# A change to a kernel

A Trainium2 kernel in raw Bass. Each change is traced through the code before it is run; then its result is given, and at the end why.

## The inputs

From the reference program:

~~~python
D_MODEL = 1024
BATCH = 1
SEQ = 1024
DEPTH = 1
D_MIX = D_MODEL
DIFF_WIDTH = D_MIX // 2
DIFF_HEADS = 4
DIFF_QK_DIM = 64
DIFF_V_DIM = DIFF_WIDTH // DIFF_HEADS
NSA_WIDTH = D_MIX - DIFF_WIDTH
NSA_HEADS = 8
NSA_HEAD_DIM = NSA_WIDTH // NSA_HEADS
NSA_KV_HEADS = 2
NSA_GROUP = NSA_HEADS // NSA_KV_HEADS
CMP_BLOCK = 32
CMP_STRIDE = 16
CMP_HIDDEN = 256
SEL_BLOCK = 64
SEL_TOPK = 8
N_LOCAL_BLOCKS = 2
FORCE_BONUS = 1000.0
WINDOW = 512
Q_BLOCK = 128
SEL_Q_BLOCK = 32
RMS_EPS = 1e-6
NEG_BIG = -1e30
COL_DIFF_Q = DIFF_HEADS * 2 * DIFF_QK_DIM
COL_DIFF_K = DIFF_HEADS * 2 * DIFF_QK_DIM
COL_DIFF_V = DIFF_WIDTH
COL_DIFF_Z = DIFF_WIDTH
COL_NSA_Q = NSA_WIDTH
COL_NSA_KV = 6 * NSA_KV_HEADS * NSA_HEAD_DIM
COL_NSA_Z = NSA_WIDTH
COL_NSA_GATE = 3 * NSA_HEADS
IN_COLS = COL_DIFF_Q + COL_DIFF_K + COL_DIFF_V + COL_DIFF_Z + COL_NSA_Q + COL_NSA_KV + COL_NSA_Z + COL_NSA_GATE
D_SSM = D_MODEL
SSM_HEAD_DIM = 64
SSM_HEADS = D_SSM // SSM_HEAD_DIM
SSM_GROUPS = 2
def setup_inputs(seed=0):
    out = dict(first_inputs(seed))
    for name, value in second_inputs(seed + 1).items():
        if name != "x":
            out[name + "_2"] = value
    return out
def setup_inputs(seed=0):
    import zlib
    import numpy as np
    out = dict(_drawn_inputs(seed))
    spreads = {}
    factors = {'norm_g': 2.929,
     'diff_q_norm_g': 5.6,
     'diff_k_norm_g': 7.11,
     'diff_lambda_q1': 64.0,
     'diff_lambda_k2': 3.408,
     'diff_subln_g': 17.455,
     'nsa_q_norm_g': 8.0,
     'nsa_k_norm_g': 8.0,
     'cmp_pos': 4.133,
     'cmp_b1': 8.0,
     'conv_b_2': 105.2,
     'd_skip_2': 200.0,
     'attn_sink_2': 62.125,
     'norm_mix_pre_2': 6.099,
     'a_log_2': 3.181,
     'ssm_norm_2': 29.694,
     'norm_mix_post_2': 22.71,
     'norm_mlp_pre_2': 22.489,
     'norm_mlp_post_2': 26.641}
    for name, (base, spread) in spreads.items():
        noise = np.random.default_rng([zlib.crc32(name.encode()), seed]).standard_normal(out[name].shape)
        drawn = base * np.exp(spread * noise) if base else spread * noise
        out[name] = __import__('jax').numpy.asarray(drawn.astype(out[name].dtype))
    for name, factor in factors.items():
        out[name] = (out[name] * factor).astype(out[name].dtype)
    return out
~~~

## The kernel

This version passes the check below. Parts that the changes do not touch are left out, as marked.

~~~python
import math
from contextlib import ExitStack
import concourse.bass as bass
from concourse import mybir
F32 = mybir.dt.float32
F32R = mybir.dt.float32r
BF16 = mybir.dt.bfloat16
I32 = mybir.dt.int32
ALU = mybir.AluOpType
ACT = mybir.ActivationFunctionType
AX_X = mybir.AxisListType.X
P = 128
SEQ = 1024
DM = 1024
NT = SEQ // P
# ... lines 16 to 33 left out
SSM_HEADS = 16
# ... lines 35 to 46 left out
class Mem:
# ... lines 48 to 51 left out
    def at(self, name, kb, shape, dtype):
        self.n += 1
        return self.nc.alloc_sbuf_tensor_at(f"{name}_{self.n}", shape, dtype,
                                            offset=ARENA + CONST_KB * KB + int(kb * KB))
# ... lines 56 to 58 left out
    def const(self, name, shape, dtype):
        size = 4
        for s in shape[1:]:
            size *= s
        if dtype == BF16:
            size //= 2
        t = self.nc.alloc_sbuf_tensor_at(name, shape, dtype, offset=self.const_at)
        self.const_at += (size + 31) // 32 * 32
        assert self.const_at <= ARENA + CONST_KB * KB, name
        return t
# ... lines 69 to 71 left out
    def link(self, ins):
        ins.then_inc(self.sem, 1)
        self.n += 1
        self.eng.wait_ge(self.sem, self.n)
def f32(ap):
    return ap.bitcast(F32)
def constants_stage(nc, sem, mem, a, S):
    C = {}
# ... lines 80 to 82 left out
    mem.kept = mem.const_at
# ... lines 84 to 124 left out
def transposed_stage(nc, sem, name, ident, n_cols, t_hi, t_lo, rowbuf, prep, psum, load=None, act_prep=None,
# ... lines 126 to 129 left out
    with nc.Block() as block:
# ... lines 131 to 135 left out
        def _(dve):
            ch = Chain(dve, dve_chain)
            def lo(t):
                for h in range(halves):
# ... lines 140 to 142 left out
                    nc.vector.tensor_tensor(t_lo[:, k:k + 4, t * P:(t + 1) * P],
                                            psum[u % 8][:].rearrange("p (k q) -> p k q", k=4),
                                            f32(t_hi[:, k:k + 4, t * P:(t + 1) * P]),
                                            ALU.subtract).then_inc(lo_done, 1)
# ... lines 147 to 167 left out
        def _(act):
            if act_prep:
                act_prep(act)
            for u in range(NT * halves):
# ... lines 172 to 174 left out
                nc.scalar.activation(t_hi[:, k:k + 4, t * P:(t + 1) * P],
                                     psum[u % 8][:].rearrange("p (k q) -> p k q", k=4),
                                     ACT.Copy).then_inc(hi_done, 1)
# ... lines 178 to 188 left out
def gemm_stage(nc, sem, name, mem, ring_kb, jobs, psum, pool_jobs=None, load_more=None):
# ... lines 190 to 224 left out
    with nc.Block() as block:
# ... lines 226 to 241 left out
        def _(act):
# ... lines 243 to 249 left out
            for n, (j, k) in enumerate(steps):
# ... lines 251 to 253 left out
                nc.scalar.activation(whi[n % RING][:, w_slice(n)], raw[n % RAW][:, w_slice(n)],
                                     ACT.Copy).then_inc(hi_ready, 1)
# ... lines 256 to 259 left out
        def _(dve):
# ... lines 261 to 269 left out
            for n, (j, k) in enumerate(steps):
# ... lines 271 to 273 left out
                nc.vector.tensor_tensor(wlo[n % RING][:, w_slice(n)], raw[n % RAW][:, w_slice(n)],
                                        f32(whi[n % RING][:, w_slice(n)]), ALU.subtract).then_inc(lo_ready, 1)
# ... lines 276 to 279 left out
        def _(pe):
            last_user = {}
            for n, (j, k) in enumerate(steps):
# ... lines 283 to 289 left out
                for aa in range(job.n_acc):
                    bank = aa % 8
# ... lines 292 to 314 left out
    def __init__(self, run, on=lambda a: True):
        self.run, self.on = run, on
# ... lines 317 to 326 left out
def params1_stage(nc, sem, mem, a, C):
# ... lines 328 to 343 left out
    with nc.Block() as block:
# ... lines 345 to 379 left out
        def _(dve):
# ... lines 381 to 390 left out
            for i in range(2):
                nc.vector.tensor_tensor_reduce(out=junk[:, i, :], in0=raw[:, 6 + 2 * i, :], in1=raw[:, 7 + 2 * i, :],
                                               scale=1.0, scalar=0.0, op0=ALU.mult, op1=ALU.add,
# ... lines 394 to 400 left out
        def _(act):
            act.wait_ge(dve_s, 20)
            nc.scalar.activation(C["lam"][:, 2:4], C["lam"][:, 0:2], ACT.Exp).then_inc(act_s, 1)
# ... lines 404 to 406 left out
def heads_stage(nc, sem, name, mem, C, items, stage_kb, tmp_kb, psum):
# ... lines 408 to 416 left out
    chain, scaled = sem(name + "_chain"), sem(name + "_scaled")
    seq = [(t, n) for t in range(NT) for n in range(len(items))]
    col = [sum(i.nm for i in items[:n]) for n in range(len(items))]
    banks, bank_end = [], []
# ... lines 421 to 450 left out
    with nc.Block() as block:
        @block.scalar
        def _(act):
# ... lines 454 to 459 left out
            nc.scalar.activation(rstd[:], ssq[:], ACT.Sqrt, scale=1.0 / HD, bias=C["eps"][:]).then_inc(root_ready, 1)
            def evacuate(s):
                for b in range(bank_end[s - 1] if s else 0, bank_end[s]):
                    if b % 2 == 0:
                        act.wait_ge(tr_ready, b + 1)
                        for cols, dst, k in dests(b):
                            nc.scalar.activation(dst, psum[b % 8][:, cols].rearrange("p (m q) -> p m q", m=k),
                                                 ACT.Copy).then_inc(act_ev, 1)
            for s, (t, n) in enumerate(seq):
# ... lines 469 to 473 left out
                for dup in range(2 if it.key else 1):
                    nc.scalar.activation(stage(s)[:, :, 0, dup, :], src, ACT.Copy).then_inc(hi_ready, 1)
# ... lines 476 to 484 left out
        def _(pool):
            for s, (t, n) in enumerate(seq):
                it = items[n]
                if s == 0:
                    pool.wait_ge(chain, 1)
# ... lines 490 to 496 left out
        def _(dve):
# ... lines 498 to 506 left out
            def lo(s):
# ... lines 508 to 511 left out
                for dup in range(2 if it.key else 1):
                    nc.vector.tensor_tensor(stage(s)[:, :, 1, dup, :], src,
                                            f32(stage(s)[:, :, 0, dup, :]), ALU.subtract).then_inc(st_ready, 1)
# ... lines 515 to 546 left out
def compress_stage(nc, sem, mem, a, C, rows, kcT_hi, kcT_lo, vbd, psum):
# ... lines 548 to 565 left out
    zero_s, kv_s, chain, act_c, tk = sem("c_zero"), sem("c_kv"), sem("c_chain"), sem("c_actc"), sem("c_tk")
# ... lines 567 to 570 left out
    with nc.Block() as block:
# ... lines 572 to 637 left out
        def _(act):
            for t in range(NT):
                act.wait_ge(tr_s, t + 1)
                for x in range(2):
                    dst, src = spread_args(0, t, x)
                    nc.scalar.activation(dst, src, ACT.Copy).then_inc(aev, 1)
            act.wait_ge(chain, 1)
            act.wait_ge(zero_s, 4)
            for x in range(2):
                for j in range(2):
                    act.wait_ge(h_s, 1 + 2 * x + j)
                    for c in range(2):
                        nc.scalar.activation(hid[x][j][:, :, c, 0:N_CMP],
                                             psum[2 * x + j][:, 0:2 * N_CMP].rearrange("p (v c) -> p v c", v=2),
                                             ACT.Silu, bias=pos_sb[:, x, j:j + 1]).then_inc(hid_s, 1)
            act.wait_ge(chain, 4)
            nc.scalar.activation(kss[:, 2:4], kss[:, 0:2], ACT.Sqrt, scale=1.0 / HD, bias=C["eps"][:]).then_inc(act_c, 1)
        @block.tensor
        def _(pe):
# ... lines 657 to 691 left out
            pe.wait_ge(chain, 11)
# ... lines 693 to 698 left out
def cmp_stage(nc, sem, mem, C, qT, kcT_hi, kcT_lo, vbd, gates, o_nsa, selT, psum, kb):
# ... lines 700 to 707 left out
    t_ready, pT_ready, o_ready, chain = sem("cm_t"), sem("cm_pT"), sem("cm_o"), sem("cm_chain")
    sel_ready, selt_ready, selt_done, o_done = sem("cm_sel"), sem("cm_selt"), sem("cm_seltd"), sem("cm_od")
    one = sem("cm_one")
    with nc.Block() as block:
# ... lines 712 to 753 left out
        def _(act):
            for t in range(NT):
                act.wait_ge(e_in, t + 1)
                nc.scalar.activation(sc[t % B][:], sc[t % B][:], ACT.Exp).then_inc(e_out, 1)
# ... lines 758 to 761 left out
        def _(dve):
            ch = Chain(dve, chain)
            m8 = [P, NSA_HEADS, 64]
            def front(t):
# ... lines 766 to 773 left out
                nc.vector.tensor_tensor(x[:], x[:], s[:, 0, :].unsqueeze(2).to_broadcast(m8),
                                        ALU.subtract).then_inc(e_in, 1)
# ... lines 776 to 827 left out
        self.t, self.q, self.k_hi, self.k_lo, self.k0, self.table, self.scale = t, q, k_hi, k_lo, k0, table, scale
# ... lines 829 to 831 left out
def attention_stage(nc, sem, name, mem, C, units, maps, psum2, psum, x_kb, pt_kb, stat_kb, store=None,
# ... lines 833 to 837 left out
    s_ready, m_ready, e_ready = sem(name + "_s"), sem(name + "_m"), sem(name + "_e")
    p_ready, t_ready, aev, dev = sem(name + "_p"), sem(name + "_t"), sem(name + "_aev"), sem(name + "_dev")
    o_ready, o_done, chain = sem(name + "_o"), sem(name + "_od"), sem(name + "_chain")
# ... lines 841 to 849 left out
    bank, freed, user, b = [], [], {}, 0
    for s in range(n_s):
        two = units[s // maps].n > 512
# ... lines 853 to 877 left out
    with nc.Block() as block:
# ... lines 879 to 883 left out
        def _(pe):
# ... lines 885 to 899 left out
            def transposes(u):
                pe.wait_ge(p_ready if maps == 2 else e_ready, u + 1)
# ... lines 902 to 931 left out
        def _(act):
            def copy(dst, src):
                return nc.scalar.activation(dst, src, ACT.Copy)
            for u in range(len(units)):
                for s in issue[u] if ahead > 2 else range(u * maps, (u + 1) * maps):
                    un = units[s // maps]
                    act.wait_ge(m_ready, s + 1)
                    nc.scalar.activation(x[s % XR][:, 0:un.n], x[s % XR][:, 0:un.n], ACT.Exp,
                                         bias=st[:, s % 16, 1:2],
                                         accum_out=st[:, s % 16, 2:3]).then_inc(e_ready, 1)
                    if un.sink is not None:
                        nc.scalar.activation(st[:, s % 16, 6:7], un.sink, ACT.Exp,
                                             bias=st[:, s % 16, 1:2]).then_inc(sink_ready, 1)
# ... lines 945 to 952 left out
        def _(dve):
# ... lines 954 to 966 left out
            def weights(u):
# ... lines 968 to 970 left out
                dve.wait_ge(e_ready, s + maps)
# ... lines 972 to 1018 left out
def norm_transposed(nc, sem, name, mem, C, src, t_hi, t_lo, psum, kb, load, loaded):
# ... lines 1020 to 1023 left out
    def act_prep(act):
# ... lines 1025 to 1030 left out
        nc.scalar.activation(stat[:, 1, :], stat[:, 0, :], ACT.Sqrt, scale=1.0 / DM,
                             bias=C["eps"][:]).then_inc(root_s, 1)
# ... lines 1033 to 1040 left out
class Weights:
    IN = 8
    def __init__(self, nc, sem, mem, name):
        self.nc, self.mem, self.name = nc, mem, name
# ... lines 1045 to 1051 left out
        if kb not in self.slots:
# ... lines 1053 to 1061 left out
        for src, kb, needs in steps:
# ... lines 1063 to 1087 left out
    def high(self, act, n):
        c = slice(0, self.width[n])
        act.wait_ge(self.w_in[n % self.IN], self.arrived[n])
        self.nc.scalar.activation(self.hi[n][:, c], self.raw[n][:, c], ACT.Copy).then_inc(self.hi_ready, 1)
# ... lines 1092 to 1096 left out
    def done(self, ins, j, k, last_acc):
        if k == self.nk[j] - 1:
            ins.then_inc(self.acc, 1)
        elif last_acc:
            ins.then_inc(self.used, 1)
    def rows(self, j, k, A, ka, tok, out, last_acc):
# ... lines 1103 to 1105 left out
        for i, (l, r) in enumerate(pairs):
            ins = self.nc.tensor.matmul(out, l, r[:, c], start=k == 0 and i == 0, stop=k == self.nk[j] - 1 and i == 2)
        self.done(ins, j, k, last_acc)
    def cols(self, j, k, A, ka, c, tok, out, last_acc):
# ... lines 1110 to 1112 left out
        for i, (l, r) in enumerate(pairs):
            ins = self.nc.tensor.matmul(out, l[:, col], r, start=k == 0 and i == 0, stop=k == self.nk[j] - 1 and i == 2)
        self.done(ins, j, k, last_acc)
def tile(t):
    return slice(t * P, (t + 1) * P)
# ... lines 1118 to 1139 left out
    psum = [big[:, 512 * i:512 * (i + 1)] for i in range(8)]
# ... lines 1141 to 1235 left out
def mix1_qkv_stage(nc, sem, mem, a, C, o_diff, o_nsa, scr_z, x1_dram, big, T, D):
    psum = [big[:, 512 * i:512 * (i + 1)] for i in range(8)]
# ... lines 1238 to 1240 left out
    H2 = 2 * SSM_HEADS
# ... lines 1242 to 1249 left out
    def v_and_dt(k):
        rows = slice(k * P, (k + 1) * P)
# ... lines 1252 to 1261 left out
    JK = w.job(8, [(keys_twice(k), first_slots[(k + 1) % KT], w.release(JQ[1], k)) for k in range(KT)])
    zt = [mem.at("pz", 49 + 4 * i, [P, DM], F32) for i in range(2)]
    row = [mem.at("prow", 73 + 4 * i, [P, DM], F32) for i in range(2)]
# ... lines 1265 to 1271 stand in the diff
    z_in, x_in = [sem(f"p_zin{i}") for i in range(2)], [sem(f"p_xin{i}") for i in range(XR)]
    zs, o_sq, o_sum, o_root, o_rec, r_done = sem("p_zs"), sem("p_osq"), sem("p_osum"), sem("p_oroot"), sem("p_orec"), \
        sem("p_row")
# ... lines 1275 to 1284 left out
    with nc.Block() as block:
        @block.sync
        def _(sp):
# ... lines 1288 to 1291 left out
            def load_x(i):
                c, t = divmod(i, NT)
# ... lines 1294 to 1327 left out
        def _(pool):
# ... lines 1329 to 1342 left out
            ch.link(nc.gpsimd.memset(hot[:], 0.0))
            for mask, fill in ((C["tri"], 0.0), (trineg, MASKED)):
                for d, sign in ((0, 1), (1, -1)):
                    ch.link(nc.gpsimd.affine_select(out=mask[:, d, :], in_=mask[:, d, :], compare_op=ALU.is_ge,
                                                    fill=fill, base=0, pattern=[[sign, P]], channel_multiplier=-sign))
            for d, r in ((0, P - 1), (1, 0)):
# ... lines 1349 to 1355 stand in the diff
            ch.link(nc.gpsimd.tensor_copy(C["hot"][:], hot[:]))
            ch.link(nc.gpsimd.tensor_copy(C["identr"][:], C["ident"][:]))
            ch.link(nc.gpsimd.tensor_copy(C["trinegr"][:], trineg[:]))
            pool.wait_ge(n_act, 1)
            ch.link(nc.gpsimd.tensor_scalar(C["nA"][:], C["nA"][:], -1.0, None, ALU.mult))
        @block.scalar
        def _(act):
# ... lines 1363 to 1366 left out
            def head_roots(t):
                act.wait_ge(o_sum, t + 1)
                nc.scalar.activation(st[:, t, 4:8], st[:, t, 0:4], ACT.Sqrt, scale=1.0 / P, bias=C["eps"][:])\
                    .then_inc(o_root, 1)
            def high(t, tr, hi):
                for h in range(2):
                    act.wait_ge(tr, 2 * t + h + 1)
                    nc.scalar.activation(hT[0][:, 4 * h:4 * h + 4, tile(t)], as_tiles(tr_bank(t, h)), ACT.Copy)\
# ... lines 1375 to 1382 left out
            def norm_root(t):
# ... lines 1384 to 1387 left out
                nc.scalar.activation(st[:, t, 11:12], st[:, t, 10:11], ACT.Sqrt, scale=1.0 / DM, bias=st[:, t, 9:10])\
# ... lines 1389 to 1422 left out
            def v_rows(t):
                w.wait_acc(act, JV, t)
                nc.scalar.activation(v2[:, t, :], psum[t % 4][:, 0:256], ACT.Copy).then_inc(dt_s, 1)
                act.wait_ge(dt_s, t + 1)
                nc.scalar.activation(dt_raw[:, t, :], psum[t % 4][:, 256:256 + H2], ACT.Copy).then_inc(v_done, 1)
            def q_cols(c):
# ... lines 1429 to 1431 left out
                for i in range(0, 8, 2):
                    w.wait_acc(act, JQ[c], i)
                    j = 4 * c + i // 2
                    nc.scalar.activation(qT[:, j, half_cols(i % 2)], psum[i][:], ACT.Copy,
                                         scale=T["qscale"][:, j:j + 1]).then_inc(q_act, 1)
# ... lines 1437 to 1442 left out
            nc.scalar.activation(C["nA"][:], C["nA"][:], ACT.Exp).then_inc(n_act, 1)
# ... lines 1444 to 1451 left out
            for i in range(8):
                w.wait_acc(act, JK, i)
                nc.scalar.activation(k_hi[:, i // 2, half_cols(i % 2)], psum[i][:], ACT.Copy).then_inc(k_act, 1)
        @block.vector
        def _(dve):
# ... lines 1457 to 1471 left out
            def low(t, hi, lo):
                for h in range(2):
                    dve.wait_ge(hi, 2 * t + h + 1)
                    nc.vector.tensor_tensor(hT[1][:, 4 * h:4 * h + 4, tile(t)], as_tiles(tr_bank(t, h)),
                                            f32(hT[0][:, 4 * h:4 * h + 4, tile(t)]), ALU.subtract).then_inc(lo, 1)
# ... lines 1477 to 1481 left out
            def bias(t):
# ... lines 1483 to 1546 left out
            for i in range(8):
                dve.wait_ge(k_act, i + 1)
                nc.vector.tensor_tensor(k_lo[:, i // 2, half_cols(i % 2)], psum[i][:],
                                        f32(k_hi[:, i // 2, half_cols(i % 2)]), ALU.subtract).then_inc(k_dve, 1)
# ... lines 1551 to 1619 left out
def params2_layout(mem, C):
    mem.const_at = mem.kept
    H2 = 2 * SSM_HEADS
    C["gain2"] = mem.const("gain2", [P, DM], F32)
# ... lines 1624 to 1630 stand in the diff
    C["convb"] = mem.const("convb", [P, XBC_TILES], F32)
    C["dtb"] = mem.const("dtb", [P, H2], F32)
    C["nA"] = mem.const("nA", [P, H2], F32)
    C["dskip"] = mem.const("dskip", [P, SSM_HEADS], F32)
    C["sink"] = mem.const("sink", [P, ATT_HEADS], F32)
def slope2(h):
    return 2.0 ** (-8.0 * (h + 1) / ATT_HEADS)
def window2_tables(nc, sem, mem, tmp_kb):
    n = 3 * P
    T = {"tab": mem.const("wtab", [P, n], BF16), "nsink": mem.const("wnsink", [P, ATT_HEADS], F32),
         "qscale": mem.const("wqscale", [P, ATT_HEADS // 2], F32)}
# ... lines 1642 to 1646 left out
        ch = Chain(pool, T["ready"])
# ... lines 1648 to 1654 left out
        ch.link(nc.gpsimd.affine_select(out=base[:], in_=base[:], compare_op=ALU.is_ge, fill=0.0,
                                        base=P, pattern=[[-1, n]], channel_multiplier=1))
        ch.link(nc.gpsimd.affine_select(out=neg[:], in_=neg[:], compare_op=ALU.is_ge, fill=0.0,
                                        base=-P, pattern=[[1, n]], channel_multiplier=-1))
        ch.link(nc.gpsimd.tensor_tensor(base[:], base[:], neg[:], ALU.add))
        ch.link(nc.gpsimd.affine_select(out=base[:], in_=base[:], compare_op=ALU.is_ge, fill=MASKED,
                                        base=0, pattern=[[1, n]], channel_multiplier=-1))
        ch.link(nc.gpsimd.affine_select(out=base[:], in_=base[:], compare_op=ALU.is_ge, fill=MASKED,
                                        base=2 * P, pattern=[[-1, n]], channel_multiplier=1))
# ... lines 1664 to 1667 left out
def window2_stage(nc, sem, mem, ident, qT, k_hi, k_lo, v2, T, q_kb, x_kb, pt_kb, y_kb, st_kb, psum, scr_yT):
    X, AHEAD, LAG, PT, Y, R = 12, 2, 2, 4, 4, 8
# ... lines 1670 to 1677 left out
    low = mem.at("w2low", st_kb, [P, R, 4], F32)
    tot = mem.at("w2tot", st_kb + 0.125, [P, R, 4], F32)
    sk = mem.at("w2sk", st_kb + 0.25, [P, R, 2, 4], F32)
    q_hi, q_lo = sem("w2_qhi"), sem("w2_qlo")
    s_ready, m_ready, e_ready = sem("w2_s"), sem("w2_m"), sem("w2_e")
# ... lines 1683 to 1712 left out
    def scale(engine, w, i):
        u = 4 * w + i
        return engine.tensor_scalar(x[u % X][:, 0:width(w)], x[u % X][:, 0:width(w)], tot[:, w % R, i:i + 1], None,
                                    ALU.mult)
    def half(h, other=0):
        at = 64 * ((h + other) % 2)
        return slice(at, at + 64)
# ... lines 1720 to 1731 left out
    with nc.Block() as block:
# ... lines 1733 to 1792 left out
        def _(act):
            def queries_hi(t):
                if t >= 2:
                    act.wait_ge(s_ready, ATT_HEADS * (t - 1))
                for h in range(2):
                    nc.scalar.activation(qs[t % 2][half(h), h:ATT_HEADS:2, :], qT[half(h), :, t * P:(t + 1) * P],
                                         ACT.Copy).then_inc(q_hi, 1)
            def exponent(w, i):
                u = 4 * w + i
                act.wait_ge(m_ready, u + 1)
                if i == 0 and w >= R:
                    wait_scaled(act, w - R)
                nc.scalar.activation(x[u % X][:, 0:width(w)], x[u % X][:, 0:width(w)], ACT.Exp, scale=-1.0,
                                     bias=low[:, w % R, i:i + 1], accum_out=tot[:, w % R, i:i + 1])\
                    .then_inc(e_ready, 1)
                if i == 3:
                    act.wait_ge(d_ready, w + 1)
                    nc.scalar.activation(sk[:, w % R, 1, :], sk[:, w % R, 0, :], ACT.Exp).then_inc(k_ready, 1)
# ... lines 1811 to 1828 left out
        def _(pool):
            def queries_lo(t, h):
# ... lines 1831 to 1834 left out
                nc.gpsimd.tensor_tensor(qs[t % 2][half(h, 1), h:ATT_HEADS:2, :], qT[half(h), :, t * P:(t + 1) * P],
                                        f32(qs[t % 2][half(h), h:ATT_HEADS:2, :]), ALU.subtract).then_inc(q_lo, 1)
                pool.wait_ge(q_lo, 2 * t + h + 1)
            for w in range(NG):
                t, g = divmod(w, G)
                pool.wait_ge(sum_ready, 2 * w + 2)
                for i in range(OF_POOL):
                    scale(nc.gpsimd, w, i).then_inc(p_pool, 1)
# ... lines 1843 to 1845 left out
        def _(dve):
            def bias_max(w, i):
# ... lines 1848 to 1853 left out
                if w >= R and i == 0:
                    dve.wait_ge(e_ready, 4 * (w - R) + 4)
                nc.vector.tensor_tensor_reduce(out=x[u % X][:, 0:width(w)], in0=psum[i][:, 0:width(w)],
                                               in1=tab[:, (k0 - t + 1) * P:(k1 - t + 1) * P],
                                               scale=-slope2(4 * g + i), scalar=nsink[:, 4 * g + i:4 * g + i + 1],
                                               op0=ALU.add, op1=ALU.min,
                                               accum_out=low[:, w % R, i:i + 1]).then_inc(m_ready, 1)
                if i == 3:
                    dve.wait_ge(m_ready, u + 1)
                    if w >= R:
                        dve.wait_ge(k_ready, w - R + 1)
                    nc.vector.tensor_tensor(sk[:, w % R, 0, :], low[:, w % R, :], nsink[:, 4 * g:4 * g + 4],
                                            ALU.subtract).then_inc(d_ready, 1)
            def sums(w):
                dve.wait_ge(k_ready, w + 1)
                dve.wait_ge(e_ready, 4 * w + 4)
# ... lines 1870 to 1872 left out
                nc.vector.reciprocal(tot[:, w % R, :], tot[:, w % R, :]).then_inc(sum_ready, 1)
            def scales(w):
                dve.wait_ge(sum_ready, 2 * w + 2)
                for i in range(OF_POOL, 4):
                    scale(nc.vector, w, i).then_inc(p_dve, 1)
            dve.wait_ge(q_hi, 2)
            for h in range(2):
                nc.vector.tensor_tensor(qs[0][half(h, 1), h:ATT_HEADS:2, :], qT[half(h), :, 0:P],
                                        f32(qs[0][half(h), h:ATT_HEADS:2, :]), ALU.subtract).then_inc(q_lo, 1)
# ... lines 1882 to 1902 left out
def xbc_z_part_stage(nc, sem, mem, C, w_in, wo, h, xraw, dt_raw, V, scr_z, scr_yT, part_dram, psum, kb, w_kb, old):
# ... lines 1904 to 1920 left out
    H = SSM_HEADS
# ... lines 1922 to 1933 left out
    with nc.Block() as block:
# ... lines 1935 to 1959 left out
        def _(act):
            silus = 0
            def steps_dt():
                act.wait_ge(dt_chain, 4)
                nc.scalar.activation(s[1][:], s[1][:], ACT.Exp).then_inc(dt_exp, 1)
# ... lines 1965 to 1967 left out
                nc.scalar.activation(V["lnd"][:], s[2][:], ACT.Ln).then_inc(dt_ln, 1)
            def take(j):
                for aa in range(8):
# ... lines 1971 to 1979 left out
                    elif j in PART and aa % 2 == 0:
                        w.wait_acc(act, j, aa)
                        act.wait_ge(z_out[aa], 32 + 16 * (j - PART[0]))
                        nc.scalar.activation(stage[aa][:], psum[aa][:], ACT.Copy).then_inc(p_act, 1)
# ... lines 1984 to 1987 left out
            for n in range(7 * KT):
# ... lines 1989 to 1992 left out
                if j == PART[0]:
                    act.wait_ge(y_in[k % 2], 16 * (k // 2 + 1))
                    act.wait_ge(*w.release(Z[1], k))
                    nc.scalar.activation(h[0][:, k, :], yraw[k % 2][:], ACT.Copy).then_inc(y_hi, 1)
# ... lines 1997 to 2003 left out
        def _(dve):
# ... lines 2005 to 2015 left out
            def steps_dt():
                ch = Chain(dve, dt_chain)
                dve.wait_ge(acc_taken, XBC_TILES)
                for d in range(2):
                    ch.link(nc.vector.tensor_tensor(s[0][:, d], dt_raw[:, :, d * H:(d + 1) * H],
                                                    C["dtb"][:, d * H:(d + 1) * H].unsqueeze(1).to_broadcast([P, NT, H]),
# ... lines 2022 to 2036 left out
                ch.link(nc.vector.tensor_tensor(V["dt"][:], s[0][:], s[3][:], ALU.add))
                ch.link(nc.vector.tensor_scalar(s[2][:], V["dt"][:], 1e-37, None, ALU.max))
                for d in range(2):
                    nc.vector.tensor_tensor(V["dA"][:, d], V["dt"][:, d],
                                            C["nA"][:, d * H:(d + 1) * H].unsqueeze(1).to_broadcast([P, NT, H]),
                                            ALU.mult).then_inc(dt_chain, 1)
            def tap(i):
                m, r = tap_of(i)
                if r == 0:
# ... lines 2046 to 2050 left out
                    ins = nc.vector.tensor_scalar(acc[m % 3][:], xraw[:, m, 0:SEQ], C["convw"][:, 0, m:m + 1], None,
                                                  ALU.mult)
                else:
                    dve.wait_ge(tap_s, i - 1)
                    ins = nc.vector.scalar_tensor_tensor(out=acc[m % 3][:], in0=xraw[:, m, r:r + SEQ],
                                                         scalar=C["convw"][:, r, m:m + 1], in1=acc[m % 3][:],
                                                         op0=ALU.mult, op1=ALU.add)
                ins.then_inc(tap_s, 1)
            for n in range(7 * KT):
                j, k = divmod(n, KT)
# ... lines 2061 to 2063 left out
                if j == PART[0]:
                    dve.wait_ge(y_hi, k + 1)
                    dve.wait_ge(*w.release(Z[1], k))
                    nc.vector.tensor_tensor(h[1][:, k, :], yraw[k % 2][:], f32(h[0][:, k, :]), ALU.subtract)\
# ... lines 2068 to 2093 left out
def scan_stage(nc, sem, mem, C, xT, X, Brow, CBT, V, y, psum, kb):
    H = SSM_HEADS
    SH = [P, H, HD]
    E = [mem.at("sdE", kb + 2 * i, [P, 4, P], F32) for i in range(4)]
    G = [mem.at("sdG", kb + 8 + 2 * i, [P, 4, P], F32) for i in range(2)]
    Xdd = [mem.at("ssx", kb + 12 + 4 * i, SH, F32) for i in range(2)]
# ... lines 2100 to 2106 stand in the diff
    exps, dtd_s, at_pe, at_a, at_d = sem("sp_exps"), sem("sp_dtd"), sem("sp_atpe"), sem("sp_ata"), sem("sp_atd")
    up_a, up_d = sem("sp_upa"), sem("sp_upd")
    r_ready, e_ready, sum_s, g_ready = sem("sd_r"), sem("sd_e"), sem("sd_sum"), sem("sd_g")
    y_ready, y_out, t_ready, t_done = sem("sd_y"), sem("sd_yo"), sem("st_r"), sem("st_done")
# ... lines 2111 to 2137 left out
    with nc.Block() as block:
        @block.gpsimd
        def _(pool):
            for n in range(NS):
# ... lines 2142 to 2148 left out
                nc.gpsimd.tensor_tensor(Xdd[n % 2][:], X[:, c, :].rearrange("p (h d) -> p h d", d=HD),
                                        V["dtd"][:, d, c, :].unsqueeze(2).to_broadcast(SH), ALU.mult)\
                    .then_inc(x_ready, 1)
                if n >= 2:
                    pool.wait_ge(exps, 3)
                    pool.wait_ge(st_ready, n - 1)
                    nc.gpsimd.tensor_tensor(decayed[d][:], state[d][:],
                                            V["eT"][:, d, c, :].unsqueeze(2).to_broadcast(SH), ALU.mult)\
# ... lines 2157 to 2163 left out
        def _(pe):
# ... lines 2165 to 2172 left out
                    last = nc.tensor.matmul(out_c[:, g * P:(g + 1) * P], xT[:, 8 + g, tile(c)], xT[:, 10 + g, tile(c)],
                                            start=True, stop=True)
                return last
            def rows(u):
                k, d = divmod(u, 2)
                c, q = divmod(k, 4)
                if u >= 4:
                    pe.wait_ge(e_ready, u - 3)
# ... lines 2181 to 2192 stand in the diff
                                        stop=True)
# ... lines 2194 to 2219 stand in the diff
                pe.wait_ge(g_ready, k + 1)
                wait_rows(pe, c, only_x=True)
                if k < 2:
# ... lines 2223 to 2261 left out
                                                state[d][:, 8 * g:8 * g + 8, :], start=True, stop=True)
                    last.then_inc(o_ready, 1)
                    busy = (tmp_s, n + 1)
# ... lines 2265 to 2274 stand in the diff
            ch.link(nc.vector.tensor_tensor(A2[:, :, :, 16:32], V["A"][:], f32(A2[:, :, :, 0:16]), ALU.subtract))
            dve.wait_ge(ends, 1)
            ch.link(nc.vector.tensor_copy(wend[:].rearrange("p d c h -> p (d c h)"), psum[7][:, 0:256]))
            nc.vector.tensor_tensor(wdec[:], wend[:], V["A"][:], ALU.subtract).then_inc(chain, 1)
# ... lines 2279 to 2282 left out
                    .then_inc(up_d, 1)
            dve.wait_ge(exps, 1)
            nc.vector.tensor_tensor(V["dtd"][:], V["dt"][:], wdec[:], ALU.mult).then_inc(dtd_s, 1)
# ... lines 2286 to 2292 stand in the diff
                dve.wait_ge(y_ready, k + 1)
                dve.wait_ge(skip_ready, skip_at(c))
                if offs:
                    dve.wait_ge(off_s, offs)
                cols = slice(q * 256, (q + 1) * 256)
                nc.vector.tensor_tensor(y[:, c, cols], psum[4 + k % 2][:, 0:256], y[:, c, cols], ALU.add)\
                    .then_inc(y_out, 1)
            def skip_at(c):
                return 1 + (2 * c if c < NT // 2 else 2 * (NT - 1 - c) + 1)
            for k in range(NQ + 1):
                c, q = divmod(k, 4)
                if k < NQ:
                    wait_bc(dve, c)
                    dve.wait_ge(e_ready, 2 * k + 2)
                    nc.vector.tensor_tensor(E[2 * k % 4][:], E[2 * k % 4][:], E[2 * k % 4 + 1][:], ALU.add)\
                        .then_inc(sum_s, 1)
                    dve.wait_ge(sum_s, k + 1)
                    if k >= 2:
                        dve.wait_ge(y_ready, k - 1)
                    nc.vector.tensor_tensor(G[k % 2][:], E[2 * k % 4][:],
                                            CBT[:, c, q // 2:q // 2 + 1, :].to_broadcast([P, 4, P]), ALU.mult)\
# ... lines 2314 to 2330 left out
                elif kind == "out":
# ... lines 2332 to 2338 left out
                    nc.vector.tensor_tensor(tmp[:], pair.rearrange("p (h d) -> p h d", d=HD),
                                            V["eA"][:, d, co, :].unsqueeze(2).to_broadcast(SH), ALU.mult)\
# ... lines 2341 to 2346 left out
                    offs = n + 1
        @block.scalar
        def _(act):
            def exp(u):
                act.wait_ge(r_ready, u + 1)
                if u >= 4:
                    act.wait_ge(g_ready, u // 2 - 1)
                nc.scalar.activation(E[u % 4][:].rearrange("p h l -> p (h l)"), psum[u % 4][:, :], ACT.Exp)\
# ... lines 2355 to 2372 stand in the diff
                exp(u)
            for k in range(NQ):
                if 2 * k + 4 < 2 * NQ:
                    exp(2 * k + 4)
                if k < 2 * len(LATE):
                    c = LATE[k // 2]
                    act.wait_ge(t_ready, k + 1)
                    if k % 2 == 0:
                        nc.scalar.activation(X[:, c, :], pair, ACT.Copy).then_inc(t_done, 1)
                    else:
                        nc.scalar.activation(Brow[:, c, :], pair[:, 0:256], ACT.Copy).then_inc(t_done, 1)
                        nc.scalar.activation(CBT[:, c, :, :].rearrange("p g l -> p (g l)"), pair[:, 512:768],
                                             ACT.Copy).then_inc(t_done, 1)
                if 2 * k + 5 < 2 * NQ:
                    exp(2 * k + 5)
def mix_mlp_stage(nc, sem, mem, a, C, y, scr_z, part_dram, x1_dram, x2_dram, out, big, stored):
    psum = [big[:, 512 * i:512 * (i + 1)] for i in range(8)]
    A_KB, R_KB, M_KB = 32, 96, 160
    T = [mem.at("mhT", A_KB + 32 * i, [P, KT, SEQ], F32R) for i in range(2)]
# ... lines 2392 to 2423 left out
    row = [mem.at("qrow", M_KB + 4 * i, [P, DM], F32) for i in range(2)]
# ... lines 2425 to 2449 left out
    def part_needed(i):
        c, t = divmod(i, NT)
# ... lines 2452 to 2459 left out
    with nc.Block() as block:
# ... lines 2461 to 2511 left out
        def _(act):
            def root(col, t, n, need, done):
                act.wait_ge(*need)
                nc.scalar.activation(st[:, col + 1, t:t + 1], st[:, col, t:t + 1], ACT.Sqrt, scale=1.0 / n,
                                     bias=C["eps"][:]).then_inc(done, 1)
# ... lines 2517 to 2563 left out
            def take(j):
# ... lines 2565 to 2572 left out
                for (g, c), d in DOWN.items():
                    if d == j and g == 0:
                        for t in range(0, NT, 2):
# ... lines 2576 to 2578 left out
                            nc.scalar.activation(y[:, t, half_cols(c)], psum[t][:], ACT.Copy).then_inc(d_act, 1)
# ... lines 2580 to 2584 left out
            def up_high(g, h, i):
                ct, th = place(g, h, i)
                act.wait_ge(f_sq, f_seq(g, h) + i + 1)
                nc.scalar.activation(fT[h][0][:, ct, half_cols(th)], sq[i % 4][:], ACT.Copy).then_inc(f_hi, 1)
# ... lines 2589 to 2609 left out
        def _(dve):
# ... lines 2611 to 2625 left out
            def low(t, hi, lo):
                for h in range(2):
                    dve.wait_ge(hi, 2 * t + h + 1)
                    nc.vector.tensor_tensor(T[1][:, 4 * h:4 * h + 4, tile(t)], as_tiles(tr_bank(t, h)),
                                            f32(T[0][:, 4 * h:4 * h + 4, tile(t)]), ALU.subtract).then_inc(lo, 1)
# ... lines 2631 to 2684 left out
            def up_low(g, h, i):
                ct, th = place(g, h, i)
                dve.wait_ge(f_hi, f_seq(g, h) + i + 1)
                nc.vector.tensor_tensor(fT[h][1][:, ct, half_cols(th)], sq[i % 4][:],
                                        f32(fT[h][0][:, ct, half_cols(th)]), ALU.subtract).then_inc(f_lo, 1)
# ... lines 2690 to 2834 left out
def second_block(nc, sem, mem, a, C, S, big, o_diff, o_nsa, x1_dram, scr_z, scr_yT, part_dram, x2_dram, out, used):
    psum = [big[:, 512 * i:512 * (i + 1)] for i in range(8)]
# ... lines 2837 to 2843 left out
    dt_raw = mem.at("dt_raw", 88, [P, NT, 2 * SSM_HEADS], F32)
    T = window2_tables(nc, sem, mem, 82)
# ... lines 2846 to 2849 left out
    V = {"big": big}
    for at, n in ((32, "A"), (33, "eA"), (34, "eT"), (35, "dtd"), (85, "dt"), (86, "lnd"), (87, "dA")):
        V[n] = mem.at("v" + n, at, [P, 2, NT, SSM_HEADS], F32)
    old = list(used)
    xbc_z_part_stage(nc, sem, mem, C, w, a["w_out_2"][0], hT, xraw, dt_raw, V, scr_z, scr_yT, part_dram, psum, 0, 153, old)
    for s in old:
        nc.release_semaphore(s)
        used.remove(s)
    y = mem.at("y", 0, [P, NT, DM], F32)
# ... lines 2859 to 2865 stand in the diff
    def sem(name, pool_dma=False):
        s = nc.alloc_semaphore(name)
        if not pool_dma:
            used.append(s)
# ... lines 2870 to 2881 left out
    mem = Mem(nc)
# ... lines 2883 to 2887 left out
        big_t = ctx.enter_context(nc.psum_tensor("banks", [P, 4096], F32))
# ... lines 2889 to 2894 left out
        C = constants_stage(nc, sem, mem, a, S)
# ... lines 2896 to 2917 left out
~~~

## The check

Each version is built for the chip and then run in the instruction-level simulator with its race detector on. The run must end, and the outputs must be finite and agree with the reference within bounds. A version can fail by a data race, a semaphore race, a deadlock, NaN or inf, wrong values, a read of memory that it has not written, or a refusal by the build. The simulator fills memory that was never written with NaN and refuses most reads of bytes that still belong to an earlier tile.

## Change 1, to the kernel above

~~~diff
--- before.py
+++ after.py
@@ -1265,7 +1265,7 @@
     XR = 3
     xt = [mem.at("pxt", 81 + 2 * i, [P, 512], F32) for i in range(XR)]
     st = mem.at("pstat", 24, [P, NT, 16], F32)
-    hot = mem.at("hot32", 73, [P, SSM_HEADS, P], F32)
+    hot = mem.at("hot32", 73, [6 * SSM_HEADS, SSM_HEADS, P], F32)
     trineg = mem.at("trineg32", 81, [P, 2, P], F32)
     x1 = [o_diff, o_nsa]
     g_in, small_in = sem("p_gin"), sem("p_small")
@@ -1349,7 +1349,7 @@
                 ch.link(nc.gpsimd.affine_select(out=C["edge"][:, d, :], in_=C["edge"][:, d, :],
                                                 compare_op=ALU.is_equal, fill=0.0, base=-r, pattern=[[0, P]],
                                                 channel_multiplier=1))
-            for part in range(P // SSM_HEADS):
+            for part in range(6):
                 ch.link(nc.gpsimd.affine_select(out=hot[:], in_=hot[:], compare_op=ALU.not_equal, fill=1.0,
                                                 base=-SSM_HEADS * part, pattern=[[-1, SSM_HEADS], [0, P]],
                                                 channel_multiplier=1))
@@ -1624,7 +1624,7 @@
     C["tri"] = mem.const("tri", [P, 2, P], F32)
     C["edge"] = mem.const("edge", [P, 2, P], F32)
     C["hot_at"] = mem.const_at
-    C["hot"] = mem.const("hot", [P, SSM_HEADS, P], F32R)
+    C["hot"] = mem.const("hot", [6 * SSM_HEADS, SSM_HEADS, P], F32R)
     C["identr"] = mem.const("identr", [P, P], F32R)
     C["trinegr"] = mem.const("trinegr", [P, 2, P], F32R)
     C["convw"] = mem.const("convw", [P, CONV, XBC_TILES], F32)
@@ -2100,7 +2100,8 @@
     decayed = [mem.at("ssd", kb + 20 + 4 * d, SH, F32) for d in range(2)]
     state = [mem.at("ss", kb + 28 + 4 * d, SH, F32) for d in range(2)]
     tmp = mem.at("sst", kb + 36, SH, F32)
-    A2 = mem.at("spA2", kb + 28, [P, 2, NT, P], F32R)
+    R = 6 * H
+    A2 = mem.at("spA2", kb + 28, [P, 2, NT, R], F32R)
     wend, wdec = mem.at("spend", kb + 36, [P, 2, NT, H], F32), mem.at("spdec", kb + 37, [P, 2, NT, H], F32)
     pair = V["big"][:, 3072:4096]
     sums, chain, ends, neg, up_pe = sem("sp_sums"), sem("sp_chain"), sem("sp_ends"), sem("sp_neg"), sem("sp_up")
@@ -2181,12 +2182,13 @@
                 bank = psum[u % 4]
                 nc.tensor.matmul(bank[:, :], C["identr"][:], C["trinegr"][:, d:d + 1, :].to_broadcast([P, 4, P]),
                                  start=True, stop=False, skip_group_check=True)
-                nc.tensor.matmul(bank[:, :], V["AT"][64:P, d, c, :], C["hot"][64:P, 4 * q:4 * q + 4, :], start=False,
-                                 stop=False, skip_group_check=True)
                 for i in range(4):
-                    last = nc.tensor.matmul(bank[:, i * P:(i + 1) * P], C["hot"][0:2 * H, 4 * q + i, :],
-                                            V["AT"][0:2 * H, d, c, :], start=False, stop=(i == 3),
-                                            skip_group_check=True)
+                    nc.tensor.matmul(bank[:, i * P:(i + 1) * P], C["hot"][0:2 * H, 4 * q + i, :],
+                                     V["AT"][0:2 * H, d, c, :], start=False, stop=False, skip_group_check=True)
+                for part in (1, 2):
+                    r = slice(2 * H * part, 2 * H * (part + 1))
+                    last = nc.tensor.matmul(bank[:, :], V["AT"][r, d, c, :], C["hot"][r, 4 * q:4 * q + 4, :], start=False,
+                                            stop=part == 2, skip_group_check=True)
                 last.then_inc(r_ready, 1)
             for d in range(2):
                 last = nc.tensor.matmul(psum[6][:, d * P:(d + 1) * P], C["tri"][:, d, :], V["dA"][:, d], start=True,
@@ -2194,26 +2196,26 @@
             last.then_inc(sums, 1)
             turn_x(0, V["big"][:, 0:1024]).then_inc(up_pe, 1)
             turn_b(0, psum[4][:, 0:256], psum[4][:, 256:512]).then_inc(up_pe, 1)
-            pe.wait_ge(chain, 4)
+            pe.wait_ge(chain, 3)
             for d in range(2):
                 last = nc.tensor.matmul(psum[7][:, d * P:(d + 1) * P], C["edge"][:, d, :], V["A"][:, d], start=True,
                                         stop=True)
             last.then_inc(ends, 1)
             turn_x(NT - 1, V["big"][:, 1024:2048]).then_inc(up_pe, 1)
             turn_b(NT - 1, psum[5][:, 0:256], psum[5][:, 256:512]).then_inc(up_pe, 1)
-            pe.wait_ge(chain, 6)
+            pe.wait_ge(chain, 5)
             pe.wait_ge(neg, 2)
             for m in range(4):
                 pe.wait_ge(up_a, 1 + m // 2)
                 for i in range(4):
-                    last = nc.tensor.transpose(psum[m][:, i * P:(i + 1) * P],
+                    last = nc.tensor.transpose(psum[m][0:R, i * P:(i + 1) * P],
                                                f32(A2[:, m // 2, 4 * (m % 2) + i, :]), C["ident"][:])
                 last.then_inc(at_pe, 1)
             pe.wait_ge(at_a, 2)
             pe.wait_ge(at_d, 2)
             for u in range(4):
                 rows(u)
-            pe.wait_ge(chain, 7)
+            pe.wait_ge(chain, 6)
             busy = (ends, 1)
             for k in range(NQ):
                 c, q = divmod(k, 4)
@@ -2265,10 +2267,8 @@
         @block.vector
         def _(dve):
             ch = Chain(dve, chain)
-            ins = nc.vector.memset(f32(A2[:, :, :, 32:64]), 0.0)
-            ch.link(ins)
-            ch.link(nc.vector.tensor_copy(A2[:, :, :, 96:112], V["lnd"][:]))
-            ch.link(nc.vector.tensor_tensor(A2[:, :, :, 112:128], V["lnd"][:], f32(A2[:, :, :, 96:112]), ALU.subtract))
+            ch.link(nc.vector.tensor_copy(A2[:, :, :, 64:80], V["lnd"][:]))
+            ch.link(nc.vector.tensor_tensor(A2[:, :, :, 80:96], V["lnd"][:], f32(A2[:, :, :, 64:80]), ALU.subtract))
             dve.wait_ge(sums, 1)
             ch.link(nc.vector.tensor_copy(V["A"][:].rearrange("p d c h -> p (d c h)"), psum[6][:, 0:256]))
             ch.link(nc.vector.tensor_copy(A2[:, :, :, 0:16], V["A"][:]))
@@ -2286,7 +2286,7 @@
             for m in (1, 3):
                 dve.wait_ge(at_pe, m + 1)
                 nc.vector.tensor_copy(V["AT"][:, m // 2, 4 * (m % 2):4 * (m % 2) + 4, :].rearrange("p c q -> p (c q)"),
-                                      psum[m][:, :]).then_inc(at_d, 1)
+                                      psum[m][0:R, :]).then_inc(at_d, 1)
             offs = 0
             def out(k):
                 c, q = divmod(k, 4)
@@ -2355,18 +2355,18 @@
                     .then_inc(e_ready, 1)
             act.wait_ge(up_pe, 1)
             nc.scalar.activation(X[:, 0, :], V["big"][:, 0:1024], ACT.Copy).then_inc(up_a, 1)
-            act.wait_ge(chain, 6)
+            act.wait_ge(chain, 5)
             for r in (0, 16):
-                nc.scalar.activation(A2[:, :, :, 64 + r:80 + r], f32(A2[:, :, :, r:r + 16]), ACT.Copy, scale=-1.0)\
+                nc.scalar.activation(A2[:, :, :, 32 + r:48 + r], f32(A2[:, :, :, r:r + 16]), ACT.Copy, scale=-1.0)\
                     .then_inc(neg, 1)
-            act.wait_ge(chain, 8)
+            act.wait_ge(chain, 7)
             nc.scalar.activation(wdec[:], wdec[:], ACT.Exp).then_inc(exps, 1)
             act.wait_ge(up_pe, 3)
             nc.scalar.activation(X[:, NT - 1, :], V["big"][:, 1024:2048], ACT.Copy).then_inc(up_a, 1)
             for m in (0, 2):
                 act.wait_ge(at_pe, m + 1)
                 nc.scalar.activation(V["AT"][:, m // 2, 4 * (m % 2):4 * (m % 2) + 4, :].rearrange("p c q -> p (c q)"),
-                                     psum[m][:, :], ACT.Copy).then_inc(at_a, 1)
+                                     psum[m][0:R, :], ACT.Copy).then_inc(at_a, 1)
             nc.scalar.activation(V["eA"][:], V["A"][:], ACT.Exp).then_inc(exps, 1)
             nc.scalar.activation(V["eT"][:], wend[:], ACT.Exp).then_inc(exps, 1)
             for u in range(4):
@@ -2859,7 +2859,7 @@
     X = mem.at("Xrow", 89, [P, NT, DM], F32)
     Brow = mem.at("Brow", 121, [P, NT, 2 * STATE], F32)
     CBT = mem.at("CBT", 129, [P, NT, SSM_GROUPS, P], F32)
-    V["AT"] = mem.at("vAT", 137, [P, 2, NT, P], F32R)
+    V["AT"] = mem.at("vAT", 137, [6 * SSM_HEADS, 2, NT, P], F32R)
     scan_stage(nc, sem, mem, C, xraw, X, Brow, CBT, V, y, psum, 145)
     mix_mlp_stage(nc, sem, mem, a, C, y, scr_z, part_dram, x1_dram, x2_dram, out[0], big, S["out"])
 def semaphores(nc, used):
~~~

### Trace

1. The hunks, in order.
 - `hot` (mix1): partitions 128 to `6 * SSM_HEADS` = 96, bytes per partition unchanged.
 - `for part in range(6)`: six `affine_select` passes instead of eight, on Pool's chain.
 - `C["hot"]`: 96 partitions, same bytes per partition.
 - `A2`: last dim 128 to `R` = 96; new local name `R`.
 - `rows(u)`: one K=64 matmul at partitions 64..127 becomes two K=32 matmuls at 32 and 64, issued after the four K=32 matmuls at 0; banks 0..3, semaphore `r_ready`.
 - PE waits: `chain` 4, 6, 7 become 3, 5, 6; transposes write `psum[m][0:R, ...]`.
 - DVE: memset removed; `lnd` high and low move from 96/112 to 64/80.
 - DVE and ACT evacuations read `psum[m][0:R, :]`.
 - ACT: negated copies move from 64.. to 32..; `chain` waits 6, 8 become 5, 7.
 - `V["AT"]`: 96 partitions.

2. The one-hot table. `memset(hot[:], 0.0)` covers all 96 partitions. The selected expression is -16·part + p - h. For part 0, p=h with h in 0..15 gets 1.0; for part 3, p=48+h; for part 5, p=80+h, ending at p=95. Every partition 0..95 therefore has exactly one head set. `tensor_copy(C["hot"][:], hot[:])` has [96,16,128] on both sides, and every Pool step is linked by a semaphore, so the six cores that own partitions 0..95 are ordered as the Trainium skill's GPSIMD page requires.
 Do later constants move? `const` sizes from `shape[1:]`: 16·128·4 = 8192 bytes as before. No address moves, so anything placed at `C["hot_at"]` sees the same offsets.

3. `A2` columns. Size is 2·8·96·4 = 6144 bytes against 8192, at kb+28 to kb+34; `wend` starts at kb+36. Writers: `A2[:, :, :, 0:16]` and `16:32` on DVE; `32 + r:48 + r` for r=0 gives 32:48 and for r=16 gives 48:64 on ACT; `64:80` and `80:96` on DVE. All 96 columns have one writer each. The memset existed only for the hole at 32:64, which is now filled by the negated A. Is any column read unwritten by the transposes? They read `A2[:, m // 2, 4 * (m % 2) + i, :]`, that is 0..95, all written. Closed, subject to the waits.

4. The chain counts, recounted.
 DVE: 1 `lnd` high, 2 `lnd` low, then `dve.wait_ge(sums, 1)`, 3 `V["A"]`, 4 A2 0:16, 5 A2 16:32, then `ends`, 6 `wend`, 7 `wdec`.
 - PE `chain` ≥ 3 precedes the edge matmul reading `V["A"]`: written by increment 3.
 - PE `chain` ≥ 5 with `neg` ≥ 2 precedes the transposes: increments 1, 2, 4, 5 and both negations are complete, since `link` makes DVE wait after each increment.
 - PE `chain` ≥ 6 precedes the scan loop: `wend` has been read out of `psum[7]`.
 - ACT `chain` ≥ 5 precedes reading `A2` 0:32: increments 4 and 5.
 - ACT `chain` ≥ 7 precedes Exp in place on `wdec`: written by increment 7, which carries `.then_inc(chain, 1)`.
 Each printed wait fell by exactly the one removed increment. Waits on `chain` in the omitted lines, if any, cannot be checked.

5. Does the shorter chain close a cycle? PE issues `sums`, the first `turn_x` and `turn_b` (`up_pe` 2), then waits for 3. DVE reaches 3 once `sums` is 1. PE then issues `ends` and `up_pe` up to 4; DVE reaches 5 before needing `ends`. ACT needs `up_pe` 1 and `chain` 5, gives `neg` 2, then needs 7, which needs `ends`, already issued by PE. PE's m=2 needs `up_a` 2, which ACT gives after `up_pe` 3. No cycle in the printed lines.
 The first DVE access is now a read of `V["lnd"]`, produced in the earlier stage by ACT's `Ln`. That stage is a separate `nc.Block()`, and the old code read `lnd` in this block as well, with no cross-engine wait in front of it. The intervening memset was a DVE write and could not order ACT's work, so the removed instruction takes no ordering with it.

6. Transposes. Input [128, 96], identity [128, 128], output [96, 128]: `psum[m][0:R, i * P:(i + 1) * P]`. For m=0 the columns are 0..511 of bank 0; for m=3, bank 3. Both fit a 2 KiB bank, start partition 0.
 Evacuations read `psum[m][0:R, :]`, [96,512], into `V["AT"]` whose partition dim is 96 and whose c and q dims flatten to 512. Shapes match in both DVE (m=1,3) and ACT (m=0,2). Partitions 96..127 of these banks are not read by the copies. `rows(u)` then opens with the `identr` matmul, `start=True`, M=128 and N=512, which overwrites the whole bank. PE waits `at_a` 2 and `at_d` 2 first. No stale or unwritten read.

7. Values in `rows(u)`. The head matmuls give, for head 4q+i, A at the free index (high plus low) on every partition. Part 1: `r` = 32:64, `V["AT"][r, d, c, :]` of [32,128] against `hot[r, 4q:4q+4, :]` of [32,4,128]: row 32+h holds -A high and row 48+h -A low, and `hot` picks that h, giving -A at the partition index. Part 2: `r` = 64:96 gives `lnd` at the partition index. The sum is mask + A(free) - A(partition) + lnd(partition), as before.
 Does the new order lose precision? For unmasked entries the mask is 0, so A and -A meet before `lnd`. For masked entries a large negative dominates and the exponent vanishes either way. The first u=0 (c=0, q=0), a middle u and the last, with c=7 and q=3, index heads up to 15. Closed.

8. Flags and operands. Only `identr` has `start=True`; all six later matmuls accumulate where the bits are set, over the same 512 columns and 128 partitions. `stop` moves to part 2, and `last.then_inc(r_ready, 1)` is on that final matmul, so `r_ready` follows the last write; the Trainium skill's TensorE page says MATMULs complete in program order. Starts 32 and 64 with K=32 are row-group starts listed as legal, and both operands of each matmul share the start.

9. Row tiles into one bank. The Trainium skill's PSUM page warns that TensorE writes from different row tiles of one tiling mode into one bank and quadrant collide on the chip. New sequence: K=32 at row 0 (four), then row 32, then row 64, all into `bank`, with no wait between. This is exactly the warned shape, so it is a real hazard on silicon. Does the check meet it? The run is in a simulator. The replaced sequence, K=64 at row 64 then K=32 at row 0 into the same bank, is also made of disjoint row groups without a wait, though in mixed modes, and that version passes. A detector looking at disjoint row groups would have refused it; one restricted to equal tile sizes cannot be excluded. This stays open, as a possible B.

10. Weighing. The table, the column layout, the counts and the shapes agree at every printed place. Certain faults: none found. Possible: the row-tile writes of step 9, if the detector models them, and an unseen wait on `chain`. The riskiest new access is the matmul reading `V["AT"][r]` and `C["hot"][r]` at 32 and 64; its data are closed by `pe.wait_ge(at_a, 2)` and `pe.wait_ge(at_d, 2)`, and its accumulation by the single `start=True` of `identr`. The forecast is a pass.

Verdict before the run: it passes the check (chance of passing: 83 in 100).

### Result

The version failed with a data race.

~~~text
PsumBankConflict: PSUM bank conflict (core 0): PE WRITE(banks) and the earlier PE WRITE(banks) both use PSUM bank 0, partitions 0-31, and nothing orders them: the earlier instruction is PE instruction #7585 and engine PE is only synchronized with PE instructions through #7580. PSUM collision: two Tensor Engine matmuls from different row tiles (stationary operands at SBUF partitions 0 and 32, tiling mode 32x128) write the same PSUM bank quadrant (partitions 0-127 and 0-127) without ordering. The PE array runs different row tiles of one tiling mode concurrently; on trn2 this is NRT error 1004 (PSUM_COLLISION) at 4 or more fp32 columns per matmul and silently wrong sums at 1-2 columns.
Prior Instruction I-19674 :  PE Matmult out=[dt.float32@banks_set+384:[[4096, 128], [1, 128]]] in=[dt.float32r@vAT_273_19510_set:[[2048, 32], [1, 128]], dt.float32r@hot_11688_set+384:[[2048, 32], [1, 128]]] start_tensor_calc=False stop_tensor_calc=False tile_size=(32, 128) tile_position=(0, 0) 
Current Instruction I-19675 :  PE Matmult out=[dt.float32@banks_set:[[4096, 128], [1, 512]]] in=[dt.float32r@hot_11688_set+65536:[[2048, 32], [1, 512]], dt.float32r@vAT_273_19510_set+65536:[[2048, 32], [1, 128]]] start_tensor_calc=False stop_tensor_calc=False tile_size=(32, 128) tile_position=(32, 0) 
~~~

## Trying a fix

Step 9 found this as a possible fault. The earlier write, I-19674, is the fourth head matmul, at partition 0; the current one, I-19675, is `part` 1, at 32. Both use mode 32x128, bank 0. `part` 2 repeats it at 64. Ordering is needed; regrouping rows restores the mode change.

~~~diff
--- before.py
+++ after.py
@@ -2183,11 +2183,10 @@
                 nc.tensor.matmul(bank[:, :], C["identr"][:], C["trinegr"][:, d:d + 1, :].to_broadcast([P, 4, P]),
                                  start=True, stop=False, skip_group_check=True)
+                nc.tensor.matmul(bank[:, :], V["AT"][0:4 * H, d, c, :], C["hot"][0:4 * H, 4 * q:4 * q + 4, :], start=False,
+                                 stop=False, skip_group_check=True)
                 for i in range(4):
-                    nc.tensor.matmul(bank[:, i * P:(i + 1) * P], C["hot"][0:2 * H, 4 * q + i, :],
-                                     V["AT"][0:2 * H, d, c, :], start=False, stop=False, skip_group_check=True)
-                for part in (1, 2):
-                    r = slice(2 * H * part, 2 * H * (part + 1))
-                    last = nc.tensor.matmul(bank[:, :], V["AT"][r, d, c, :], C["hot"][r, 4 * q:4 * q + 4, :], start=False,
-                                            stop=part == 2, skip_group_check=True)
+                    last = nc.tensor.matmul(bank[:, i * P:(i + 1) * P], C["hot"][4 * H:R, 4 * q + i, :],
+                                            V["AT"][4 * H:R, d, c, :], start=False, stop=(i == 3),
+                                            skip_group_check=True)
                 last.then_inc(r_ready, 1)
             for d in range(2):
@@ -2268,10 +2267,10 @@
         def _(dve):
             ch = Chain(dve, chain)
-            ch.link(nc.vector.tensor_copy(A2[:, :, :, 64:80], V["lnd"][:]))
-            ch.link(nc.vector.tensor_tensor(A2[:, :, :, 80:96], V["lnd"][:], f32(A2[:, :, :, 64:80]), ALU.subtract))
+            ch.link(nc.vector.tensor_copy(A2[:, :, :, 0:16], V["lnd"][:]))
+            ch.link(nc.vector.tensor_tensor(A2[:, :, :, 16:32], V["lnd"][:], f32(A2[:, :, :, 0:16]), ALU.subtract))
             dve.wait_ge(sums, 1)
             ch.link(nc.vector.tensor_copy(V["A"][:].rearrange("p d c h -> p (d c h)"), psum[6][:, 0:256]))
-            ch.link(nc.vector.tensor_copy(A2[:, :, :, 0:16], V["A"][:]))
-            ch.link(nc.vector.tensor_tensor(A2[:, :, :, 16:32], V["A"][:], f32(A2[:, :, :, 0:16]), ALU.subtract))
+            ch.link(nc.vector.tensor_copy(A2[:, :, :, 64:80], V["A"][:]))
+            ch.link(nc.vector.tensor_tensor(A2[:, :, :, 80:96], V["A"][:], f32(A2[:, :, :, 64:80]), ALU.subtract))
             dve.wait_ge(ends, 1)
             ch.link(nc.vector.tensor_copy(wend[:].rearrange("p d c h -> p (d c h)"), psum[7][:, 0:256]))
@@ -2358,5 +2357,5 @@
             act.wait_ge(chain, 5)
             for r in (0, 16):
-                nc.scalar.activation(A2[:, :, :, 32 + r:48 + r], f32(A2[:, :, :, r:r + 16]), ACT.Copy, scale=-1.0)\
+                nc.scalar.activation(A2[:, :, :, 32 + r:48 + r], f32(A2[:, :, :, 64 + r:80 + r]), ACT.Copy, scale=-1.0)\
                     .then_inc(neg, 1)
             act.wait_ge(chain, 7)
~~~

Rows 0:64 now hold `lnd` and -A for one K=64 matmul, and rows 64:96 hold A for four K=32 matmuls of one row tile. The mode changes from 128 to 64 to 32 rows, as in the passing kernel, so no equal-mode row tiles meet in a bank. All 96 columns stay written, and `chain` keeps seven increments. The remaining risk is a left-out reader of `A2` or `V["AT"]`, or a later fault so far hidden. Chance of passing: 90 in 100.

The patched version passed the check.

The run confirms that the regrouped rows remove the reported conflict and that the moved columns of `A2` still agree with `hot`; the patched version was not run on a chip. The patch cures the fault by the rule on equal tiling modes. "Ordering is needed" in the try was too strict: no wait was added, and it was enough that no two different row tiles of one mode write the bank in a call of `rows(u)`. The table and `V["AT"]` keep 96 partitions, and `A2` keeps 96 columns in its last dimension. Given up are the two K=32 full-width matmuls and the order with the head matmuls first. No other printed place needs mending.

## Why change 1 failed

The deciding rule is in the message and in the Trainium skill's PSUM page: TensorE writes from different row tiles of one tiling mode may not meet unordered in one bank and quadrant. Before the change the two row groups differed in height, K=64 beside K=32, so they were not tiles of one mode. On trn2, matmuls of 128 and 512 columns that do meet give error 1004.

The trace in hindsight. Step 9 reached the cause and left it open; step 10 then discounted it and forecast a pass. Step 9 used the passing kernel as evidence that the detector might not object.

That kernel had K=64 at row 64 beside K=32 at row 0, two different modes, so its pass said nothing about equal modes. Step 9 noted "though in mixed modes" and granted that a detector "restricted to equal tile sizes cannot be excluded", but the forecast did not follow from that. The patched version returns to mixed heights with the groups swapped, K=64 at row 0 and K=32 at row 64, and passes.

Step 8 leaned on matmuls completing in program order and on the starts being legal. Neither makes writes from concurrent row tiles safe within one bank. Step 10 closed the accumulation by `start=True`, which orders nothing between tiles, and listed no certain fault. It also called the reads of `V["AT"][r]` and `C["hot"][r]` the riskiest access, while the fault lay in the writes of those matmuls to `bank`. Steps 3 and 4 hold.

To carry over. When a matmul is split into smaller K slices at other start partitions, compare the tile size and row of every pair, adjacent or not, that writes one PSUM bank and quadrant: equal sizes at different rows with nothing to order them are a collision, and a passing version with mixed sizes does not clear them.
